# A change to a kernel

A Trainium2 kernel in raw Bass. Each change is traced through the code before it is run; then its result is given, and at the end why.

## The inputs

From the reference program:

~~~python
D_MODEL = 1024
BATCH = 1
SEQ = 256
DEPTH = 1
DEC_BATCH = 8
DEC_SEQ = 4
PAST_LEN = 256
PAGE_SIZE = 128
HEAD_DIM = 64
H_A = 8
HKV_A = 1
G_A = H_A // HKV_A
H_IDX = 8
D_IDX = 64
TOPK_A_MAX = 256
H_B = 8
HKV_B = 2
G_B = H_B // HKV_B
MOBA_BLOCK = 256
TOPK_B = 3
D_FF = 2752
ROPE_THETA = 10000.0
EPS = 1e-6
Q_BLOCK = 128
W_QA = H_A * HEAD_DIM
W_KA = HKV_A * HEAD_DIM
W_VA = HKV_A * HEAD_DIM
W_QI = H_IDX * D_IDX
W_KI = D_IDX
W_WI = H_IDX
W_QB = H_B * HEAD_DIM
W_KB = HKV_B * HEAD_DIM
W_VB = HKV_B * HEAD_DIM
N_IN = W_QA + W_KA + W_VA + W_QI + W_KI + W_WI + W_QB + W_KB + W_VB + 2 * D_MODEL
kernel_name = "hybrid_dsa_moba_macaron_step"
_drawn_inputs = setup_inputs
def setup_inputs(seed: int = 0) -> dict:
    key = jax.random.key(seed)
    ks = jax.random.split(key, 32)
    n_pages = PAST_LEN // PAGE_SIZE
    n_used = DEC_BATCH * n_pages
    n_pool = n_used + n_used // 4
    def nrm(k, shape, scale=1.0):
        return jax.random.normal(k, shape, jnp.float32) * scale
    def gain(k, shape):
        return 1.0 + 0.01 * jax.random.normal(k, shape, jnp.float32)
    page_table = jax.random.permutation(ks[7], n_pool)[:n_used].reshape(DEC_BATCH, n_pages).astype(jnp.int32)
    return {
        "x_prompt": nrm(ks[0], (BATCH, SEQ, D_MODEL)),
        "x_sample": nrm(ks[1], (DEC_BATCH, DEC_SEQ, D_MODEL)),
        "cache_k_a": nrm(ks[2], (DEPTH, n_pool, PAGE_SIZE, HKV_A, HEAD_DIM)),
        "cache_v_a": nrm(ks[3], (DEPTH, n_pool, PAGE_SIZE, HKV_A, HEAD_DIM)),
        "cache_kidx_a": nrm(ks[4], (DEPTH, n_pool, PAGE_SIZE, D_IDX)),
        "cache_k_b": nrm(ks[5], (DEPTH, n_pool, PAGE_SIZE, HKV_B, HEAD_DIM)),
        "cache_v_b": nrm(ks[6], (DEPTH, n_pool, PAGE_SIZE, HKV_B, HEAD_DIM)),
        "page_table": page_table,
        "ffn1_norm": gain(ks[8], (DEPTH, D_MODEL)),
        "ffn1_w_in": nrm(ks[9], (DEPTH, D_MODEL, 2 * D_FF), D_MODEL ** -0.5),
        "ffn1_w_out": nrm(ks[10], (DEPTH, D_FF, D_MODEL), D_FF ** -0.5),
        "mix_norm": gain(ks[11], (DEPTH, D_MODEL)),
        "w_in": nrm(ks[12], (DEPTH, D_MODEL, N_IN), D_MODEL ** -0.5),
        "q_norm_a": gain(ks[13], (DEPTH, HEAD_DIM)),
        "k_norm_a": gain(ks[14], (DEPTH, HEAD_DIM)),
        "q_norm_b": gain(ks[15], (DEPTH, HEAD_DIM)),
        "k_norm_b": gain(ks[16], (DEPTH, HEAD_DIM)),
        "gate_bias": nrm(ks[17], (DEPTH, 2 * D_MODEL), 0.01),
        "w_up_a": nrm(ks[18], (DEPTH, H_A * HEAD_DIM, D_MODEL), (H_A * HEAD_DIM) ** -0.5),
        "w_up_b": nrm(ks[19], (DEPTH, H_B * HEAD_DIM, D_MODEL), (H_B * HEAD_DIM) ** -0.5),
        "w_out": nrm(ks[20], (DEPTH, D_MODEL, D_MODEL), D_MODEL ** -0.5),
        "ffn2_norm": gain(ks[21], (DEPTH, D_MODEL)),
        "ffn2_w_in": nrm(ks[22], (DEPTH, D_MODEL, 2 * D_FF), D_MODEL ** -0.5),
        "ffn2_w_out": nrm(ks[23], (DEPTH, D_FF, D_MODEL), D_FF ** -0.5),
    }
def setup_inputs(seed=0):
    import zlib
    import numpy as np
    out = dict(_drawn_inputs(seed))
    spreads = {}
    factors = {'ffn1_norm': 7.722,
     'mix_norm': 4.898,
     'q_norm_a': 52.953,
     'k_norm_a': 32.371,
     'q_norm_b': 56.998,
     'k_norm_b': 22.032,
     'gate_bias': 64.0,
     'ffn2_norm': 42.088}
    for name, (base, spread) in spreads.items():
        noise = np.random.default_rng([zlib.crc32(name.encode()), seed]).standard_normal(out[name].shape)
        drawn = base * np.exp(spread * noise) if base else spread * noise
        out[name] = __import__('jax').numpy.asarray(drawn.astype(out[name].dtype))
    for name, factor in factors.items():
        out[name] = (out[name] * factor).astype(out[name].dtype)
    return out
~~~

## The kernel

This version passes the check below. Parts that the changes do not touch are left out, as marked.

~~~python
from contextlib import ExitStack
import numpy as np
import concourse.bass as bass
from concourse import mybir
F32 = mybir.dt.float32
F32R = mybir.dt.float32r
BF16 = mybir.dt.bfloat16
I32 = mybir.dt.int32
ALU = mybir.AluOpType
ACT = mybir.ActivationFunctionType
AX = mybir.AxisListType.X
P = 128
EPS = 1e-6
ROPE_THETA = 10000.0
NEG = -float(2.0 ** 100)
TAKEN = -3.0e38
TAKEN_LIMIT = -2.0e38
NP_TOK, N_SEQ, N_NEW = 256, 8, 4
NS_TOK = N_SEQ * N_NEW
N = NP_TOK + NS_TOK
PAST = 256
PAGE = 128
NPG = PAST // PAGE
HD = 64
HEADS = 8
TOPK_PROMPT = NP_TOK // 4
TOPK_SAMPLE = (PAST + N_NEW) // 4
NK_S = PAST + NS_TOK
D = 1024
KB = D // P
DFF = 2752
FB = -(-DFF // P)
FTAIL = DFF - (FB - 1) * P
TC = 256
NR, NU = 3, 4
AHEAD = NU
C_ID, C_SWAP, C_BLK, C_ONE = 0, P, 2 * P, 3 * P
C_COS, C_SIN = 4 * P, 4 * P + N
C_CAUSAL = C_SIN + N
C_MASKS = C_CAUSAL + 2 * P
C_EXP = C_MASKS + NK_S
C_EXPT = C_EXP + 2 * P
C_HSEL = C_EXPT + 2 * NS_TOK
C_ALL = C_HSEL + HEADS
def shape_constants():
# ... lines 46 to 48 left out
    pos = np.concatenate([np.arange(NP_TOK), np.tile(PAST + np.arange(N_NEW), N_SEQ)]).astype(np.float32)
    ang = (pos[None, :] * inv[:, None]).astype(np.float32)
    c[:, C_COS:C_COS + N] = np.tile(np.cos(ang), (4, 1))
    c[:, C_SIN:C_SIN + N] = np.tile(np.concatenate([-np.sin(ang), np.sin(ang)]), (2, 1))
# ... lines 53 to 69 left out
def weight_plan():
    tiles, units, first = [], [], {}
    def ffn(f):
        first[f"G{f}"] = len(tiles), len(units)
        w = f"ffn{f}_w_in"
        for t in range(FB // 2):
            width = min(TC, DFF - TC * t)
            n = len(tiles)
            for c0 in (0, DFF):
                tiles.append([(0, P, 0, KB, 0, width, w, 0, c0 + TC * t)])
            for m in range(2):
                for g in range(2):
                    units.append((n + g, m * P, min(P, width - m * P), KB))
        first[f"D{f}"] = len(tiles), len(units)
        w = f"ffn{f}_w_out"
        for c in range(D // TC):
            for k0 in range(0, FB, KB):
                kb = min(KB, FB - k0)
                n = len(tiles)
                full = kb - (k0 + kb == FB)
                tiles.append([(0, P, 0, full, 0, TC, w, k0 * P, c * TC)])
                if full < kb:
                    tiles[-1].append((0, FTAIL, full, 1, 0, TC, w, (FB - 1) * P, c * TC))
                units.extend((n, m * P, P, kb) for m in range(2))
    def one(*cols):
        tiles.append([(0, P, 0, KB, a, w, "w_in", 0, s) for a, w, s in cols])
    ffn(1)
    first["P"] = len(tiles), len(units)
# ... lines 98 to 111 left out
    at = lambda m, a: [(a + qbh[2 * m + s][0], HD, qbh[2 * m + s][2]) for s in range(2)]
# ... lines 113 to 136 left out
U_QI, U_KA, U_KI, U_KB, U_VB, U_VW, U_QB, U_QA, U_GATE, U_END = 0, 4, 5, 6, 7, 8, 9, 13, 17, 33
NORMED = [U_KA, U_KB] + list(range(U_QB, U_QA + 4))
LAST_QUERY = {U_KB: 0, U_QB + 3: 1, U_QA + 3: 2}
ROTATED = [u for u in range(U_GATE) if u not in (U_VB, U_VW)]
GAIN_OF = {U_KA: 41, U_KB: 43} | {u: 42 for u in range(U_QB, U_QB + 4)} | {u: 40 for u in range(U_QA, U_QA + 4)}
GAIN_ROWS = 44
IDX, MOBA, DSA = 0, 1, 2
N_STEPS = 24
STEPS_OF_SLOT = {12 + i: [2 * i, 2 * i + 1] for i in range(4)} | {u: [u - 9] for u in range(17, U_END)}
KEY_SLOTS = {u: (2 * u - 2, 2 * u - 1) for u in range(1, 7)}
TOK_SLOT = 11
ROT_DELAY = 3
CHORE_SLOT, CHORES_PER_SLOT = 18, 3
def step_kind(m):
    kind, a = divmod(m, 8)
    return (kind, 1, a) if a < 4 else (kind, 0, a - 4) if a < 6 else (kind, 2, a - 6)
def step_heads(form, i):
    return (i // 2, [2 * (i % 2), 2 * (i % 2) + 1], 2 * P) if form == 1 else (i, [0, 1, 2, 3], P)
def out_group(m):
    kind, form, i = step_kind(m)
    g = (kind - 1) * 3 + {1: 0, 0: 1, 2: 2}[form]
    return g, i == {1: 3, 0: 1, 2: 1}[form]
def build(nc, a, o):
    tiles, units, first = weight_plan()
# ... lines 161 to 168 left out
    with ctx:
        sems = {}
        def sem(name):
            sems[name] = ctx.enter_context(nc.semaphore(name))
            return sems[name]
        here = [-(-nc.sbuf_base // 128) * 128]
        def sb(name, shape, dt=F32, at=None):
            size = int(np.prod(shape[1:])) * (2 if dt == BF16 else 4)
            where = here[0] if at is None else at
            t = nc.alloc_sbuf_tensor_at(name, shape, dt, offset=where)
            if at is None:
                here[0] += -(-size // 32) * 32
            return t, where
        def new(name, shape, dt=F32):
            return sb(name, shape, dt)[0]
        raw = new("raw", [P, NR, KB, TC])
        whi = new("whi", [P, NU, KB, P], F32R)
        wlo = new("wlo", [P, NU, KB, P], F32R)
# ... lines 187 to 189 left out
        hhi, at_h = sb("hhi", [P, FB, N], F32R)
        hlo = new("hlo", [P, FB, N], F32R)
        blk = lambda i: at_h + i * N * 4
        xtok, _ = sb("xtok", [P, 3, D], at=at_h)
        qi, _ = sb("qi", [P, 4, N], at=blk(0))
        qb, _ = sb("qb", [P, 4, N], at=blk(4))
        qa, _ = sb("qa", [P, 4, N], at=blk(8))
        bhi, _ = sb("bhi", [P, 4, N], F32R, at=blk(0))
        blo, _ = sb("blo", [P, 4, N], F32R, at=blk(12))
        ahi, _ = sb("ahi", [P, 4, N], F32R, at=blk(4))
        alo, _ = sb("alo", [P, 4, N], F32R, at=blk(16))
        gates, _ = sb("gates", [P, 16, N], at=blk(20))
        kv, _ = sb("kv", [P, 5, N], at=blk(36))
        roots, _ = sb("roots", [P, 2, N], at=blk(41))
        masksb, _ = sb("masksb", [NS_TOK, NK_S], BF16, at=blk(43))
        expb, _ = sb("expb", [NS_TOK, 2 * P], BF16, at=blk(43) + 2 * NK_S)
        kt, at_kt = sb("kt", [P, 3, N_SEQ, PAST])
        ytok, _ = sb("ytok", [P, 3, D], at=at_kt)
        mhi, _ = sb("mhi", [P, KB, N], F32R, at=blk(36))
        mlo, _ = sb("mlo", [P, KB, N], F32R, at=at_kt)
# ... lines 210 to 216 left out
        tmp = new("tmp", [P, 2, 1, N])
        act_tmp = new("act_tmp", [P, 2, 1, N])
        rms, ssq = act_tmp[:, 0, 0, :], act_tmp[:, 1, 0, :]
        rstd = new("rstd", [P, N])
        sq_block = (act_tmp[:, 0, 0, :], rstd[:, :])
        eps_col = new("eps_col", [P, 16])
# ... lines 223 to 225 left out
        rows, _ = sb("rows", [GAIN_ROWS, P], at=at_att)
# ... lines 227 to 247 left out
        ps = [ctx.enter_context(nc.psum_tensor(f"ps{i}", [P, 512], F32)) for i in range(8)]
        zloc = ([qi[:, i, :] for i in range(4)] + [kv[:, i, :] for i in range(5)]
                + [qb[:, i, :] for i in range(4)] + [qa[:, i, :] for i in range(4)])
        KT_OF = {IDX: 0, MOBA: 1, DSA: 2}
        Q_OF = {IDX: qi, MOBA: qb, DSA: qa}
        K_OF = {IDX: kv[:, 1, :], MOBA: kv[:, 2, :], DSA: kv[:, 0, :]}
        c_ = lambda at, n, rows_=P: cst[0:rows_, at:at + n]
        raw_in = [sem(f"raw_in{i}") for i in range(NR)]
        up_b_done, a_gated, b_gated, x_rest_in = [sem(s) for s in "up_b_done a_gated b_gated x_rest_in".split()]
        (const_in, consts_in, x_in, rows_in, ptab_in, pages_in, out_done, gains_T, gains_ready, scaled_gains, masks_ready,
         xT_done, x_ready, squares_ready, ms_done, root_ready, rstd_ready, scaled, n_hi, n_lo,
         w_hi, w_lo, unit_done, gate_scaled, up_scaled, silu_done, pair_free, prod_ready, h_hi, h_lo, down_evac, keysT_done, keysT_act, keysT_dve,
# ... lines 260 to 270 left out
        LOOP_TILES, LOOP_UNITS, LOOP_PAIRS = 6, 12, 6
        G_LOOPS = FB // 2 // 3
        G_HEAD = 2
        D_LOOPS = D // TC // 2
        FIRST_SPLITS = {4: (0,), 7: (1,), 8: (2, 3)}
        MS_AFTER = (2, 1)
        MS_BANK = (7, 0, 7)
        BANKS_FREE = 3
        DOWN_FREE = 3
        UP_A_BANK = (0, 1, 4, 5)
        UP_B_BANK = (7, 6, 2, 3)
        KEYS_BANK = (3, 0)
        def landed_per_turn(n):
            return landed[n + LOOP_TILES] - landed[n]
        def keys_of(g):
            return kt[:, g // 4, :, :].rearrange("p b k -> p (b k)")[:, (g % 4) * 512:(g % 4 + 1) * 512]
        def index_among(u, those):
            return those.index(u)
        def sample_columns(ap, kind, s):
            order = "p (b s m t) -> p s m b t" if kind == MOBA else "p (b m s t) -> p s m b t"
            return ap.rearrange(order, b=N_SEQ, m=4, s=2, t=N_NEW)[:, s]
        def z_bank(u):
            return (6, 7, 1, 2)[u] if u < 4 else 6 + u % 2
        def last_of_bank(u):
            return u - 2 if u >= 6 else u - 4
        def out_views(t, bank, kind, form):
            if form < 2:
                return [(t[:, :, form * P:(form + 1) * P], bank[:, :].rearrange("p (m q) -> p m q", m=4))]
            halves = [slice(s * HD, (s + 1) * HD) for s in range(2)]
            return [(t[h, :, NP_TOK:N].rearrange("p m (b t) -> p m b t", t=N_NEW),
                     sample_columns(bank[h, 0:2 * P], kind, s)) for s, h in enumerate(halves)]
        block = ctx.enter_context(nc.Block())
        @block.sync
        def _(sp):
            def load(n, it=None, turns=1):
                if n >= NR:
                    free = max(tile_split[n - NR + LOOP_TILES * i] - LOOP_UNITS * i for i in range(turns))
                    free = free if it is None else free + LOOP_UNITS * it
                    sp.wait_ge(w_hi, free)
                    sp.wait_ge(w_lo, free)
                for p0, np_, k0, nk, c0, w, name, r0, s0 in tiles[n]:
                    src = a[name][r0:r0 + nk * np_, :]
                    if it is None:
                        src = src[:, s0:s0 + w]
                    else:
                        step = tiles[n + LOOP_TILES][0][8] - tiles[n][0][8]
                        src = src[:, bass.ds(it * step + s0, w)]
                    sp.dma_start(raw[p0:p0 + np_, n % NR, k0:k0 + nk, c0:c0 + w],
                                 src.rearrange("(k p) c -> p k c", p=np_)).then_inc(raw_in[n % NR], 16)
            sp.dma_start(xtok[0:NS_TOK, 2, :], a["x_sample"].rearrange("b t d -> (b t) d")).then_inc(x_in, 16)
            for cols, x_part_in in ((slice(0, D // 2), x_in), (slice(D // 2, D), x_rest_in)):
                sp.dma_start(xtok[:, 0:2, cols], a["x_prompt"].rearrange("b (t p) d -> p (b t) d", p=P)[:, :, cols])\
                    .then_inc(x_part_in, 16)
            for f in (1, 2):
                g0, d0 = first[f"G{f}"][0], first[f"D{f}"][0]
                for n in range(LOOP_TILES):
                    load(g0 + n)
                with sp.Fori(0, G_LOOPS - 1) as it:
                    for n in range(LOOP_TILES):
                        load(g0 + LOOP_TILES + n, it, G_LOOPS - 1)
                for n in range(G_LOOPS * LOOP_TILES, 2 * (FB // 2)):
                    load(g0 + n)
                with sp.Fori(0, D_LOOPS) as it:
                    for n in range(LOOP_TILES):
                        load(d0 + n, it, D_LOOPS)
                if f == 1:
                    for n in range(first["P"][0], first["G2"][0]):
                        load(n)
            yp, ys = o["y_prompt"].rearrange("b (t p) d -> p (b t) d", p=P), o["y_sample"].rearrange("b t d -> (b t) d")
            for k0, k1 in ((0, 4), (4, 6), (6, KB)):
                sp.wait_ge(y_ready, k1)
                cols = slice(k0 * P, k1 * P)
                sp.dma_start(yp[:, :, cols], ytok[:, 0:2, cols]).then_inc(out_done, 16)
                sp.dma_start(ys[:, cols], ytok[0:NS_TOK, 2, cols]).then_inc(out_done, 16)
            sp.wait_ge(out_done, 16 * 16)
        @block.gpsimd
        def _(pool):
            pool_ops = [0]
            def squares(r, ready, base):
                n = pool_ops[0]
                for k in range(KB + 1):
                    if k < KB:
# ... lines 353 to 355 left out
                        dst = sq_block[k % 2] if k else ssq
                        nc.gpsimd.tensor_tensor(dst, x[:, k, :], x[:, k, :], ALU.mult).then_inc(pool_chain, 1)
                    if k >= 2:
                        pool.wait_ge(pool_chain, n + 2 * k - 2)
# ... lines 360 to 362 left out
            squares(0, x_ready, 0)
            nc.gpsimd.dma_start(ptab[:], a["page_table"].rearrange("a b -> (a b)")[None, :]).then_inc(ptab_in, 16)
            pool.wait_ge(ptab_in, 16)
            n_pool = a["cache_k_a"].shape[1]
# ... lines 367 to 381 left out
            def sample_queries(kind):
                if kind == IDX:
                    pool.wait_ge(keysT_done, 12)
                    nc.gpsimd.memset(qz[:], 0.0).then_inc(qz_zero, 1)
                    pool.wait_ge(qz_zero, 1)
                for s in range(2):
                    half = slice(s * HD, (s + 1) * HD)
                    dst = sample_columns(qz[half, kind, :], kind, s)
                    src = Q_OF[kind][half, :, NP_TOK:N].rearrange("p m (b t) -> p m b t", t=N_NEW)
                    nc.gpsimd.tensor_copy(dst, src).then_inc(qz_ready, 1)
                    pool.wait_ge(qz_ready, 2 * kind + s + 1)
            def weigh(m):
                kind, form, i = step_kind(m)
                nh, w = {1: (2, 2 * P), 0: (4, P), 2: (1, NK_S)}[form]
                pool.wait_ge(rinv_ready, m - 7)
                pool.wait_ge(soft_done, m + 1)
                pv = probs[:, m % 2, 0:nh * w].rearrange("p (h k) -> p h k", h=nh)
                r = rinv[:, 4 * m:4 * m + nh].unsqueeze(2).to_broadcast([P, nh, w])
                nc.gpsimd.tensor_tensor(pv, pv, r, ALU.mult).then_inc(probs_ready, 1)
# ... lines 401 to 431 left out
        def _(act):
            act.dma_start(cst[:, 0:P], a["constants"][:, 0:P]).then_inc(const_in, 16)
            act.dma_start(rows[:], a["gain_rows"]).then_inc(rows_in, 16)
            def split_hi(v, it=0):
                n, c0, w, nk = units[v]
                step = 0 if isinstance(it, int) else landed_per_turn(n)
                act.wait_ge(raw_in[n % NR], landed[n] + step * it)
                if v >= NU:
                    act.wait_ge(unit_done, v - NU + 1 + LOOP_UNITS * it)
                nc.scalar.activation(whi[:, v % NU, 0:nk, 0:w], raw[:, n % NR, 0:nk, c0:c0 + w], ACT.Copy)\
                    .then_inc(w_hi, 1)
            preloads = [0]
            def preload(function):
                c = 5 + preloads[0]
                preloads[0] += 1
                nc.scalar.activation(eps_col[:, c:c + 1], eps_col[:, 0:1], function)
            def root(r):
                act.wait_ge(ms_done, r + 1)
                nc.scalar.activation(rms, ps[MS_BANK[r]][:, 0:N], ACT.Sqrt, bias=eps_col[:, 0:1]).then_inc(root_ready, 1)
            def norm_hi(r, k, it=0):
                act.wait_ge(scaled, KB * r + k + 1 + 4 * it)
                at = slice(k, k + 1) if isinstance(it, int) else bass.ds(4 * it + k, 1)
                nc.scalar.activation(nhi[:, at, :], tmp[:, k % 2, :, :], ACT.Copy).then_inc(n_hi, 1)
            for k in range(KB + 1):
                if k < KB:
# ... lines 457 to 463 left out
                    act.dma_start(cst[:, P:], a["constants"][:, P:]).then_inc(consts_in, 16)
            act.wait_ge(masks_ready, 1)
            def pair(f, p, it=0):
                v = first[f"G{f}"][1] + 2 * p + 1
                gp = (f - 1) * FB + p
                w = units[v][2]
                if p == 0:
                    split_hi(v - 1 + AHEAD)
                    split_hi(v + AHEAD)
                    preload(ACT.Sqrt)
                    root(0 if f == 1 else 2)
                    preload(ACT.Silu)
                act.wait_ge(gate_scaled, gp + 1 + LOOP_PAIRS * it)
                nc.scalar.activation(act_tmp[0:w, p % 2, 0, :], act_tmp[0:w, p % 2, 0, :], ACT.Silu).then_inc(silu_done, 1)
                if p:
                    split_hi(v - 1 + AHEAD, it)
                    split_hi(v + AHEAD, it)
                act.wait_ge(prod_ready, gp + 1 + LOOP_PAIRS * it)
                at = slice(p, p + 1) if isinstance(it, int) else bass.ds(LOOP_PAIRS * it + p, 1)
                nc.scalar.activation(hhi[0:w, at, :], tmp[0:w, p % 2, :, :], ACT.Copy).then_inc(h_hi, 1)
            def gate_up(f):
                for p in range(G_HEAD):
                    pair(f, p)
                with act.Fori(0, G_LOOPS) as it:
                    for p in range(G_HEAD, G_HEAD + LOOP_PAIRS):
                        pair(f, p, it)
                for p in range(G_HEAD + G_LOOPS * LOOP_PAIRS, FB):
                    pair(f, p)
            def down_turn(it):
                v0 = first["D1"][1]
                for j in range(LOOP_UNITS):
                    if j % 6 >= 4:
                        norm_hi(1, 2 * (j // 6) + j % 6 - 4, it)
                    split_hi(v0 + j + AHEAD, it)
# ... lines 498 to 534 left out
            def outputs_hi(m):
                if 8 <= m - 2 < N_STEPS and out_group(m - 2)[1]:
                    g = out_group(m - 2)[0]
                    kind, form, _ = step_kind(m - 2)
                    act.wait_ge(pv_done, m - 2 - 8 + 1)
                    dst_t = bhi if kind == MOBA else ahi
                    for dst, src in out_views(dst_t, ps[5 - g % 2], kind, form):
                        ins = nc.scalar.activation(dst, src, ACT.Copy)
                    ins.then_inc(out_hi, 1)
            for u in range(U_END):
# ... lines 545 to 548 left out
                if u == TOK_SLOT:
# ... lines 550 to 554 left out
                    for name, c0, w in (("k_a", 0, 64), ("kidx", 64, 64), ("k_b", 128, 128), ("v_b", 256, 128), ("v_a", 384, 64)):
                        act.dma_start(o[f"new_{name}_p"], tok[:, 0:2, c0:c0 + w]).then_inc(out_done, 16)
                        act.dma_start(o[f"new_{name}_s"], tok[0:NS_TOK, 2, c0:c0 + w]).then_inc(out_done, 16)
                split_hi(vp + u + AHEAD)
                for m in STEPS_OF_SLOT.get(u, []):
# ... lines 560 to 563 left out
                if u - 1 in NORMED:
                    i = index_among(u - 1, NORMED)
                    act.wait_ge(zms_done, i + 1)
                    if i >= 2:
                        act.wait_ge(zn_ready, i - 1)
                    nc.scalar.activation(roots[:, i % 2, :], ps[5][:, 0:N], ACT.Sqrt, bias=eps_col[:, 0:1]).then_inc(zroot_ready, 1)
                    if i == len(NORMED) - 1:
                        preload(ACT.Exp)
                if u in NORMED:
# ... lines 573 to 575 left out
                    if i >= 2:
                        act.wait_ge(zms_done, i - 1)
                    nc.scalar.activation(act_tmp[:, i % 2, 0, :], z, ACT.Square).then_inc(zsq_ready, 1)
                    act.wait_ge(zsq_ready, i + 1)
                    nc.scalar.activation(z, z, ACT.Copy, scale=gains[:, GAIN_OF[u]:GAIN_OF[u] + 1]).then_inc(zg_ready, 1)
# ... lines 581 to 589 left out
            def gate(j):
                for b in (j, 8 + j):
                    act.wait_ge(z_ready, U_GATE + b + 1)
                    nc.scalar.activation(gates[:, b, :], gates[:, b, :], ACT.Sigmoid,
                                         bias=gains[:, 24 + b:25 + b]).then_inc(sig_ready, 1)
# ... lines 595 to 600 left out
            for j in range(8):
                split_hi(vu + j + AHEAD)
                act.wait_ge(m_scaled, j + 1)
                nc.scalar.activation(mhi[:, j, :], tmp[:, j % 2, 0, :], ACT.Copy).then_inc(m_hi, 1)
                if j < 4:
                    gate(j + 4)
# ... lines 607 to 616 left out
        def _(dve):
            chained = [0]
            def link(ins):
                chained[0] += 1
                ins.then_inc(dve_chain, 1)
                dve.wait_ge(dve_chain, chained[0])
            def split_lo(v, it=0):
                n, c0, w, nk = units[v]
                dve.wait_ge(w_hi, v + 1 + LOOP_UNITS * it)
                nc.vector.tensor_tensor(wlo[:, v % NU, 0:nk, 0:w], raw[:, n % NR, 0:nk, c0:c0 + w],
                                        whi[:, v % NU, 0:nk, 0:w].bitcast(F32), ALU.subtract).then_inc(w_lo, 1)
            nc.vector.memset(eps_col[:, 0:1], EPS).then_inc(masks_ready, 1)
            nc.vector.memset(eps_col[:, 1:2], 0.0).then_inc(pair_free, BANKS_FREE)
            nc.vector.memset(eps_col[:, 2:3], 0.0).then_inc(down_evac, DOWN_FREE)
            dve.wait_ge(gains_T, 1)
            nc.vector.tensor_copy(gains[:], ps[0][:, 0:GAIN_ROWS]).then_inc(gains_ready, 1)
            dve.wait_ge(gains_ready, 1)
            for c in (40, 42):
                nc.vector.tensor_scalar(gains[:, c:c + 1], gains[:, c:c + 1], HD ** -0.5, None, ALU.mult).then_inc(scaled_gains, 1)
            def scale(r, k, ready, base, it=0):
                dve.wait_ge(ready, base + k + 1 + 4 * it)
                if isinstance(it, int):
                    at, g = slice(k, k + 1), slice(8 * r + k, 8 * r + k + 1)
                    if k >= 2:
                        dve.wait_ge(n_lo, KB * r + k - 1)
                else:
                    at, g = bass.ds(4 * it + k, 1), bass.ds(4 * it + 8 * r + k, 1)
                    dve.wait_ge(n_lo, KB * r + k - 1 + 4 * it)
                nc.vector.tensor_scalar(tmp[:, k % 2, :, :], x[:, at, :], gains[:, g], None, ALU.mult).then_inc(scaled, 1)
            def norm_lo(r, k, it=0):
                dve.wait_ge(n_hi, KB * r + k + 1 + 4 * it)
                at = slice(k, k + 1) if isinstance(it, int) else bass.ds(4 * it + k, 1)
                nc.vector.tensor_tensor(nlo[:, at, :], tmp[:, k % 2, :, :], nhi[:, at, :].bitcast(F32),
                                        ALU.subtract).then_inc(n_lo, 1)
            def inverse_rms(r):
                dve.wait_ge(root_ready, r + 1)
                link(nc.vector.reciprocal(rstd[:], rms))
# ... lines 654 to 661 left out
            nc.vector.tensor_copy(idb[:], c_(C_ID, P)).then_inc(masks_ready, 1)
            nc.vector.tensor_copy(causalb[:], c_(C_CAUSAL, 2 * P)).then_inc(masks_ready, 1)
            def pair(f, p, it=0):
                v = first[f"G{f}"][1] + 2 * p + 1
                gp = (f - 1) * FB + p
                w = units[v][2]
                if p == 0:
                    split_lo(v - 1 + AHEAD)
                    split_lo(v + AHEAD)
                    inverse_rms(0 if f == 1 else 2)
                dve.wait_ge(unit_done, v + 1 + LOOP_UNITS * it)
                nc.vector.tensor_tensor(act_tmp[0:w, p % 2, 0, :], ps[2 * (p % 3)][0:w, 0:N], rstd[0:w, :],
                                        ALU.mult).then_inc(gate_scaled, 1)
                if gp >= 2:
                    dve.wait_ge(h_lo, gp - 1 + LOOP_PAIRS * it)
                nc.vector.tensor_tensor(tmp[0:w, p % 2, 0, :], ps[2 * (p % 3) + 1][0:w, 0:N], rstd[0:w, :],
                                        ALU.mult).then_inc(pair_free, 1)
                if p:
                    split_lo(v - 1 + AHEAD, it)
                dve.wait_ge(silu_done, gp + 1 + LOOP_PAIRS * it)
                dve.wait_ge(pair_free, gp + 1 + BANKS_FREE + LOOP_PAIRS * it)
                nc.vector.tensor_tensor(tmp[0:w, p % 2, 0, :], act_tmp[0:w, p % 2, 0, :], tmp[0:w, p % 2, 0, :],
                                        ALU.mult).then_inc(prod_ready, 1)
                if p:
                    split_lo(v + AHEAD, it)
                dve.wait_ge(h_hi, gp + 1 + LOOP_PAIRS * it)
                at = slice(p, p + 1) if isinstance(it, int) else bass.ds(LOOP_PAIRS * it + p, 1)
                nc.vector.tensor_tensor(hlo[0:w, at, :], tmp[0:w, p % 2, :, :], hhi[0:w, at, :].bitcast(F32),
                                        ALU.subtract).then_inc(h_lo, 1)
            def gate_up(f):
                for p in range(G_HEAD):
                    pair(f, p)
                with dve.Fori(0, G_LOOPS) as it:
                    for p in range(G_HEAD, G_HEAD + LOOP_PAIRS):
                        pair(f, p, it)
                for p in range(G_HEAD + G_LOOPS * LOOP_PAIRS, FB):
                    pair(f, p)
            def down_turn(f, it, q0=0):
                v0 = first[f"D{f}"][1] + 6 * q0
                for j in range(LOOP_UNITS):
                    q, i = divmod(j, 6)
                    if i >= 4:
                        m = i - 4
                        dve.wait_ge(unit_done, v0 + j + 1 + LOOP_UNITS * it)
                        k = 2 * (q0 + q) + m
                        xk = x[:, k:k + 1, :] if isinstance(it, int) else x[:, bass.ds(4 * it + k, 1), :]
                        bank = ps[(6, 4)[q % 2] + m]
                        nc.vector.scalar_tensor_tensor(xk, bank[:, 0:N].unsqueeze(1), 0.5, xk, ALU.mult, ALU.add)\
                            .then_inc(down_evac, 1)
                        if f == 1:
                            scale(1, k, down_evac, DOWN_FREE, it)
                            norm_lo(1, k, it)
                    if f == 1 and i == 4:
                        continue
                    if f == 1 and i == 5:
                        split_lo(v0 + j - 1 + AHEAD, it)
                    if v0 + j + AHEAD < len(units):
                        split_lo(v0 + j + AHEAD, it)
                    if f == 2 and i == 2 and q0 + q:
                        for k in (2 * (q0 + q) - 2, 2 * (q0 + q) - 1):
                            y_out(k)
# ... lines 723 to 728 left out
            def top_k(work, rounds, final, mask, kind_final):
                r = work.shape[0]
                def one_round(n):
                    link(nc.vector.max(best[0:r, :], work[:]))
                    if n == rounds - 1 and kind_final:
                        link(nc.vector.memset(best[0:r, kind_final:8], TAKEN))
                    link(nc.vector.match_replace(work[:], best[0:r, :], work[:], TAKEN))
                def finish():
                    link(nc.vector.tensor_scalar(work[:], work[:], TAKEN_LIMIT, NEG, ALU.is_gt, ALU.mult))
                    nc.vector.tensor_tensor(final[:], work[:], mask, ALU.add).then_inc(sel_ready, 1)
                return [lambda n=n: one_round(n) for n in range(rounds)] + [finish]
# ... lines 740 to 742 left out
            def attend(m):
                if 8 <= m < N_STEPS:
                    kind, form, i = step_kind(m)
                    nh, w = {1: (2, 2 * P), 0: (4, P), 2: (1, NK_S)}[form]
                    dve.wait_ge(logits_done, m + 1)
                    nc.vector.tensor_reduce(nmax[:, 4 * m:4 * m + nh], ps[m % 2][:, 0:nh * w].rearrange("p (h k) -> p h k", h=nh),
                                            AX, ALU.max, negate=True).then_inc(max_done, 1)
                if m == 8:
                    dve.wait_ge(score_ps, 2)
                    nc.vector.tensor_tensor(acc_s[:], ps[3][0:NS_TOK, 0:NK_S], c_(C_MASKS, NK_S, NS_TOK), ALU.add)\
                        .then_inc(score_ready, 1)
                    dve.wait_ge(score_ready, 1)
# ... lines 755 to 775 left out
            def outputs_lo(m):
                if 8 <= m - 2 < N_STEPS and out_group(m - 2)[1]:
                    g = out_group(m - 2)[0]
                    kind, form, _ = step_kind(m - 2)
                    dve.wait_ge(out_hi, g + 1)
                    lo_t, hi_t = (blo, bhi) if kind == MOBA else (alo, ahi)
                    for (dst, src), (hi, _) in zip(out_views(lo_t, ps[5 - g % 2], kind, form),
                                                   out_views(hi_t, ps[5 - g % 2], kind, form)):
                        ins = nc.vector.tensor_tensor(dst, src, hi.bitcast(F32), ALU.subtract)
                    ins.then_inc(out_lo, 1)
            for u in range(U_END):
# ... lines 787 to 801 left out
                if u < U_GATE:
                    w = units[vp + u][2]
                    nc.vector.tensor_tensor(zloc[u][0:w], bank[0:w, 0:N], rstd[0:w, :], ALU.mult).then_inc(z_ready, 1)
                else:
                    nc.vector.tensor_tensor(gates[:, u - U_GATE, :], bank[:, 0:N], rstd[:], ALU.mult).then_inc(z_ready, 1)
                if u:
                    split_lo(vp + u + AHEAD)
# ... lines 809 to 841 left out
            def merged_lo(j):
                dve.wait_ge(m_hi, j + 1)
                nc.vector.tensor_tensor(mlo[:, j, :], tmp[:, j % 2, 0, :], mhi[:, j, :].bitcast(F32), ALU.subtract).then_inc(m_lo, 1)
            def gate_b(j):
                dve.wait_ge(sig_ready, 2 * j + 2)
                dve.wait_ge(up_b_done, j + 1)
                nc.vector.tensor_tensor(gates[:, 8 + j, :], gates[:, 8 + j, :], ps[UP_B_BANK[j % 4]][:, 0:N],
                                        ALU.mult).then_inc(b_gated, 1)
# ... lines 850 to 854 left out
            for j in range(8):
                dve.wait_ge(unit_done, vu + j + 1)
                nc.vector.tensor_tensor(gates[:, j, :], gates[:, j, :], ps[UP_A_BANK[j % 4]][:, 0:N],
                                        ALU.mult).then_inc(a_gated, 1)
                dve.wait_ge(a_gated, j + 1)
                dve.wait_ge(b_gated, j + 1)
                nc.vector.tensor_tensor(tmp[:, j % 2, 0, :], gates[:, j, :], gates[:, 8 + j, :], ALU.add).then_inc(m_scaled, 1)
                if j < 6:
                    split_lo(vu + j + AHEAD)
# ... lines 864 to 869 left out
            for j in range(8):
                dve.wait_ge(unit_done, vo + j + 1)
                nc.vector.tensor_tensor(x[:, j, :], ps[7 - j % 2][:, 0:N], x[:, j, :], ALU.add).then_inc(o_evac, 1)
                scale(2, j, o_evac, 0)
# ... lines 874 to 879 left out
            def y_out(k):
                dve.wait_ge(yT_done, k + 1)
                bank = ps[k % 2]
                nc.vector.tensor_copy(ytok[:, 0:2, k * P:(k + 1) * P], bank[:, 0:2 * P].rearrange("p (t c) -> p t c", t=2))
                nc.vector.tensor_copy(ytok[0:NS_TOK, 2, k * P:(k + 1) * P], bank[0:NS_TOK, 2 * P:3 * P]).then_inc(y_ready, 1)
            for turn in range(D_LOOPS):
                down_turn(2, 0, 2 * turn)
            for k in range(KB - 2, KB):
                y_out(k)
        @block.tensor
        def _(pe):
            def unit(v, out, xs, it=0, kl=None, start=True, stop=True, wait_x=None, done=None):
                n, c0, w, nk = units[v]
                pe.wait_ge(w_lo, v + 1 + LOOP_UNITS * it)
                ks = range(nk) if kl is None else kl
                for i, k in enumerate(ks):
                    if wait_x:
                        wait_x(k)
                    hi, lo, r = xs(k)
                    h, l = whi[0:r, v % NU, k, 0:w], wlo[0:r, v % NU, k, 0:w]
                    nc.tensor.matmul(out[0:w, 0:N], h, hi, start=start and i == 0, stop=False)
                    nc.tensor.matmul(out[0:w, 0:N], h, lo, start=False, stop=False)
                    ins = nc.tensor.matmul(out[0:w, 0:N], l, hi, start=False, stop=stop and i == len(ks) - 1)
                ins.then_inc(unit_done if done is None else done, 1)
            ident = c_(C_ID, P)
            pe.wait_ge(const_in, 16)
            pe.wait_ge(rows_in, 16)
            nc.tensor.transpose(ps[0][:, 0:GAIN_ROWS], rows[:], cst[0:GAIN_ROWS, C_ID:C_ID + GAIN_ROWS]).then_inc(gains_T, 1)
            for k in range(KB):
                if k == 0:
# ... lines 910 to 919 left out
            def mean_square(r):
                if r == 0:
                    pe.wait_ge(consts_in, 16)
                pe.wait_ge(squares_ready, r + 1)
                nc.tensor.matmul(ps[MS_BANK[r]][:, 0:N], c_(C_ONE, P), ssq, start=True, stop=True).then_inc(ms_done, 1)
            normed = lambda k: (nhi[:, k, :], nlo[:, k, :], P)
            def pair(f, p, it=0, r=None):
                v = first[f"G{f}"][1] + 2 * p
                pe.wait_ge(pair_free, (f - 1) * FB + p + 1 + LOOP_PAIRS * it)
                for g in range(2):
                    wait_x = (lambda k: pe.wait_ge(n_lo, KB * r + k + 1)) if r is not None and g == 0 else None
                    unit(v + g, ps[2 * (p % 3) + g], normed, it, wait_x=wait_x)
                    if p < G_HEAD and 2 * p + g == MS_AFTER[f - 1]:
                        mean_square((0, 2)[f - 1])
            def gate_up(f, r):
                for p in range(G_HEAD):
                    pair(f, p, r=r if p == 0 else None)
                with pe.Fori(0, G_LOOPS) as it:
                    for p in range(G_HEAD, G_HEAD + LOOP_PAIRS):
                        pair(f, p, it)
                for p in range(G_HEAD + G_LOOPS * LOOP_PAIRS, FB):
                    pair(f, p)
            def down_turn(f, it, q0=0, between=None):
                v = first[f"D{f}"][1] + 6 * q0
                for q in range(2):
                    pe.wait_ge(down_evac, KB * (f - 1) + 2 * (q0 + q) + DOWN_FREE - 2 + 4 * it)
                    for t in range(3):
                        pe.wait_ge(h_lo, (f - 1) * FB + min(FB, KB * (t + 1)))
                        for m in range(2):
                            xs = lambda k, t=t: (hhi[0:FTAIL if KB * t + k == FB - 1 else P, KB * t + k, :],
                                                 hlo[0:FTAIL if KB * t + k == FB - 1 else P, KB * t + k, :],
                                                 FTAIL if KB * t + k == FB - 1 else P)
                            unit(v + 6 * q + 2 * t + m, ps[(6, 4)[q] + m], xs, it, start=t == 0, stop=t == 2)
                        if between:
                            between(3 * q + t, it)
            def keys_T(g):
                if g == 0:
                    pe.wait_ge(pages_in, 16 * 7 * N_SEQ * NPG)
                if g == 1:
                    pe.wait_ge(root_ready, 2)
                if g >= 2:
                    pe.wait_ge((keysT_act, keysT_dve)[g % 2], g // 2)
                for j in range(4):
                    ins = nc.tensor.transpose(ps[KEYS_BANK[g % 2]][:, j * P:(j + 1) * P], kraw[:, g // 4, (g % 4) * 4 + j, :], ident)
                ins.then_inc(keysT_done, 1)
# ... lines 965 to 1010 left out
            def sample_scores():
                pe.wait_ge(wexp_ready, 2)
                for g in range(2):
                    pe.wait_ge(soft_done, 6 + g + 1)
                    nc.tensor.matmul(ps[3][0:NS_TOK, 0:NK_S], wexp[:, g, :], probs[:, g, 0:NK_S],
                                     start=g == 0, stop=g == 1).then_inc(score_ps, 1)
# ... lines 1017 to 1151 left out
            def y_T(k):
                pe.wait_ge(down_evac, DOWN_FREE + KB + k + 1)
                if k >= 2:
                    pe.wait_ge(y_ready, k - 1)
                for t in range(3):
                    r = P if t < 2 else NS_TOK
                    ins = nc.tensor.transpose(ps[k % 2][0:r, t * P:(t + 1) * P], x[:, k, t * P:t * P + r], ident)
                ins.then_inc(yT_done, 1)
            def y_T_before(q):
                for k in (2 * q - 2, 2 * q - 1):
                    y_T(k)
# ... lines 1163 to 1166 left out
INPUTS = ("x_prompt x_sample cache_k_a cache_v_a cache_kidx_a cache_k_b cache_v_b page_table ffn1_w_in "
          "ffn1_w_out w_in w_up_a w_up_b w_out ffn2_w_in ffn2_w_out").split()
WIDE_GAINS = "ffn1_norm mix_norm ffn2_norm gate_bias".split()
HEAD_GAINS = "q_norm_a k_norm_a q_norm_b k_norm_b".split()
LAYER_WEIGHTS = "ffn1_w_in ffn1_w_out w_in w_up_a w_up_b w_out ffn2_w_in ffn2_w_out".split()
def kernel(**inputs):
# ... lines 1173 to 1176 left out
    for name in INPUTS:
        v = np.ascontiguousarray(inputs[name])
        arrays[f"in_{name}"] = v
        a[name] = nc.dram_tensor(f"in_{name}", v.shape, mybir.dt.from_np(v.dtype), kind="ExternalInput").ap()
# ... lines 1181 to 1183 left out
    rows += [np.tile(np.asarray(inputs[n]).reshape(1, HD), (1, 2)) for n in HEAD_GAINS]
    arrays["in_gain_rows"] = np.ascontiguousarray(np.concatenate(rows))
    a["gain_rows"] = nc.dram_tensor("in_gain_rows", (GAIN_ROWS, P), F32, kind="ExternalInput").ap()
    arrays["in_constants"] = shape_constants()
    a["constants"] = nc.dram_tensor("in_constants", (P, C_ALL), F32, kind="ExternalInput").ap()
# ... lines 1189 to 1193 left out
    for name, shape in returned:
        t = nc.dram_tensor(f"out_{name}", shape, F32, kind="ExternalOutput").ap()
# ... lines 1196 to 1204 left out
~~~

## The check

Each version is built for the chip and then run in the instruction-level simulator with its race detector on. The run must end, and the outputs must be finite and agree with the reference within bounds. A version can fail by a data race, a semaphore race, a deadlock, NaN or inf, wrong values, a read of memory that it has not written, or a refusal by the build. The simulator fills memory that was never written with NaN and refuses most reads of bytes that still belong to an earlier tile.

## Change 1, to the kernel above

~~~diff
--- before.py
+++ after.py
@@ -72,14 +72,19 @@
     def ffn(f):
         first[f"G{f}"] = len(tiles), len(units)
         w = f"ffn{f}_w_in"
-        for t in range(FB // 2):
-            width = min(TC, DFF - TC * t)
+        for t in range(FB // 2 - 1):
             n = len(tiles)
             for c0 in (0, DFF):
-                tiles.append([(0, P, 0, KB, 0, width, w, 0, c0 + TC * t)])
+                tiles.append([(0, P, 0, KB, 0, TC, w, 0, c0 + TC * t)])
             for m in range(2):
                 for g in range(2):
-                    units.append((n + g, m * P, min(P, width - m * P), KB))
+                    units.append((n + g, m * P, P, KB))
+        n = len(tiles)
+        for c0, width in (((FB - 2) * P, P), ((FB - 1) * P, FTAIL)):
+            tiles.append([(0, P, 0, KB, 0, 2 * width, w, 0, (c0, c0 + width))])
+        for m in range(2):
+            for g in range(2):
+                units.append((n + g, m * P, P, KB))
         first[f"D{f}"] = len(tiles), len(units)
         w = f"ffn{f}_w_out"
         for c in range(D // TC):
@@ -89,7 +94,7 @@
                 full = kb - (k0 + kb == FB)
                 tiles.append([(0, P, 0, full, 0, TC, w, k0 * P, c * TC)])
                 if full < kb:
-                    tiles[-1].append((0, FTAIL, full, 1, 0, TC, w, (FB - 1) * P, c * TC))
+                    tiles[-1] += [(s * FTAIL, FTAIL, full, 1, 0, TC, w, (FB - 1) * P, c * TC) for s in range(2)]
                 units.extend((n, m * P, P, kb) for m in range(2))
     def one(*cols):
         tiles.append([(0, P, 0, KB, a, w, "w_in", 0, s) for a, w, s in cols])
@@ -146,7 +151,7 @@
 KEY_SLOTS = {u: (2 * u - 2, 2 * u - 1) for u in range(1, 7)}
 TOK_SLOT = 11
 ROT_DELAY = 3
-CHORE_SLOT, CHORES_PER_SLOT = 18, 3
+CHORE_SLOT, CHORES_PER_SLOT = 20, 3
 def step_kind(m):
     kind, a = divmod(m, 8)
     return (kind, 1, a) if a < 4 else (kind, 0, a - 4) if a < 6 else (kind, 2, a - 6)
@@ -253,6 +258,7 @@
         K_OF = {IDX: kv[:, 1, :], MOBA: kv[:, 2, :], DSA: kv[:, 0, :]}
         c_ = lambda at, n, rows_=P: cst[0:rows_, at:at + n]
         raw_in = [sem(f"raw_in{i}") for i in range(NR)]
+        tail_in = sem("tail_in")
         up_b_done, a_gated, b_gated, x_rest_in = [sem(s) for s in "up_b_done a_gated b_gated x_rest_in".split()]
         (const_in, consts_in, x_in, rows_in, ptab_in, pages_in, out_done, gains_T, gains_ready, scaled_gains, masks_ready,
          xT_done, x_ready, squares_ready, ms_done, root_ready, rstd_ready, scaled, n_hi, n_lo,
@@ -277,6 +283,7 @@
         MS_BANK = (7, 0, 7)
         BANKS_FREE = 3
         DOWN_FREE = 3
+        TAIL_IN = 33
         UP_A_BANK = (0, 1, 4, 5)
         UP_B_BANK = (7, 6, 2, 3)
         KEYS_BANK = (3, 0)
@@ -309,6 +316,11 @@
                     sp.wait_ge(w_hi, free)
                     sp.wait_ge(w_lo, free)
                 for p0, np_, k0, nk, c0, w, name, r0, s0 in tiles[n]:
+                    if isinstance(s0, tuple):
+                        for g, landed_sem in ((0, raw_in[n % NR]), (1, tail_in)):
+                            src = a[name][:, g * DFF + s0[0]:g * DFF + s0[1]].rearrange("(k p) c -> p k c", p=P)
+                            sp.dma_start(raw[:, n % NR, :, g * (w // 2):(g + 1) * (w // 2)], src).then_inc(landed_sem, 16)
+                        continue
                     src = a[name][r0:r0 + nk * np_, :]
                     if it is None:
                         src = src[:, s0:s0 + w]
@@ -466,7 +478,7 @@
             def pair(f, p, it=0):
                 v = first[f"G{f}"][1] + 2 * p + 1
                 gp = (f - 1) * FB + p
-                w = units[v][2]
+                w = P if p < FB - 1 else FTAIL
                 if p == 0:
                     split_hi(v - 1 + AHEAD)
                     split_hi(v + AHEAD)
@@ -477,6 +489,8 @@
                 nc.scalar.activation(act_tmp[0:w, p % 2, 0, :], act_tmp[0:w, p % 2, 0, :], ACT.Silu).then_inc(silu_done, 1)
                 if p:
                     split_hi(v - 1 + AHEAD, it)
+                    if p == LOOP_PAIRS:
+                        act.wait_ge(tail_in, 32 * (f - 1) + 1 + 32 * it)
                     split_hi(v + AHEAD, it)
                 act.wait_ge(prod_ready, gp + 1 + LOOP_PAIRS * it)
                 at = slice(p, p + 1) if isinstance(it, int) else bass.ds(LOOP_PAIRS * it + p, 1)
@@ -628,6 +642,7 @@
             nc.vector.memset(eps_col[:, 0:1], EPS).then_inc(masks_ready, 1)
             nc.vector.memset(eps_col[:, 1:2], 0.0).then_inc(pair_free, BANKS_FREE)
             nc.vector.memset(eps_col[:, 2:3], 0.0).then_inc(down_evac, DOWN_FREE)
+            nc.vector.memset(eps_col[:, 3:4], 0.0).then_inc(tail_in, TAIL_IN)
             dve.wait_ge(gains_T, 1)
             nc.vector.tensor_copy(gains[:], ps[0][:, 0:GAIN_ROWS]).then_inc(gains_ready, 1)
             dve.wait_ge(gains_ready, 1)
@@ -664,17 +679,19 @@
             def pair(f, p, it=0):
                 v = first[f"G{f}"][1] + 2 * p + 1
                 gp = (f - 1) * FB + p
-                w = units[v][2]
+                bank, up_bank, w, up = ps[2 * (p % 3)], ps[2 * (p % 3) + 1], P, slice(0, P)
+                if p == FB - 1:
+                    up_bank, w, up = bank, FTAIL, slice(FTAIL, 2 * FTAIL)
                 if p == 0:
                     split_lo(v - 1 + AHEAD)
                     split_lo(v + AHEAD)
                     inverse_rms(0 if f == 1 else 2)
-                dve.wait_ge(unit_done, v + 1 + LOOP_UNITS * it)
-                nc.vector.tensor_tensor(act_tmp[0:w, p % 2, 0, :], ps[2 * (p % 3)][0:w, 0:N], rstd[0:w, :],
+                dve.wait_ge(unit_done, v + 1 + LOOP_UNITS * it if p != FB - 2 else v + 3)
+                nc.vector.tensor_tensor(act_tmp[0:w, p % 2, 0, :], bank[0:w, 0:N], rstd[0:w, :],
                                         ALU.mult).then_inc(gate_scaled, 1)
                 if gp >= 2:
                     dve.wait_ge(h_lo, gp - 1 + LOOP_PAIRS * it)
-                nc.vector.tensor_tensor(tmp[0:w, p % 2, 0, :], ps[2 * (p % 3) + 1][0:w, 0:N], rstd[0:w, :],
+                nc.vector.tensor_tensor(tmp[0:w, p % 2, 0, :], up_bank[up, 0:N], rstd[up, :],
                                         ALU.mult).then_inc(pair_free, 1)
                 if p:
                     split_lo(v - 1 + AHEAD, it)
@@ -686,7 +703,8 @@
                     split_lo(v + AHEAD, it)
                 dve.wait_ge(h_hi, gp + 1 + LOOP_PAIRS * it)
                 at = slice(p, p + 1) if isinstance(it, int) else bass.ds(LOOP_PAIRS * it + p, 1)
-                nc.vector.tensor_tensor(hlo[0:w, at, :], tmp[0:w, p % 2, :, :], hhi[0:w, at, :].bitcast(F32),
+                dst = hlo[:, at, :] if p < FB - 1 else hhi[FTAIL:2 * FTAIL, at, :]
+                nc.vector.tensor_tensor(dst, tmp[0:w, p % 2, :, :], hhi[0:w, at, :].bitcast(F32),
                                         ALU.subtract).then_inc(h_lo, 1)
             def gate_up(f):
                 for p in range(G_HEAD):
@@ -888,7 +906,7 @@
                 y_out(k)
         @block.tensor
         def _(pe):
-            def unit(v, out, xs, it=0, kl=None, start=True, stop=True, wait_x=None, done=None):
+            def unit(v, out, xs, it=0, kl=None, start=True, stop=True, wait_x=None, done=None, count=1):
                 n, c0, w, nk = units[v]
                 pe.wait_ge(w_lo, v + 1 + LOOP_UNITS * it)
                 ks = range(nk) if kl is None else kl
@@ -899,8 +917,14 @@
                     h, l = whi[0:r, v % NU, k, 0:w], wlo[0:r, v % NU, k, 0:w]
                     nc.tensor.matmul(out[0:w, 0:N], h, hi, start=start and i == 0, stop=False)
                     nc.tensor.matmul(out[0:w, 0:N], h, lo, start=False, stop=False)
-                    ins = nc.tensor.matmul(out[0:w, 0:N], l, hi, start=False, stop=stop and i == len(ks) - 1)
-                ins.then_inc(unit_done if done is None else done, 1)
+                    ins = nc.tensor.matmul(out[0:w, 0:N], l, hi, start=False, stop=stop and done is not False and i == len(ks) - 1)
+                if done is not False:
+                    ins.then_inc(unit_done if done is None else done, count)
+            def tail_block(v, out):
+                n, _, _, nk = units[v]
+                nc.tensor.matmul(out[:, 0:N], whi[:, v % NU, nk - 1, :], hhi[:, FB - 1, :], start=False, stop=False)
+                nc.tensor.matmul(out[:, 0:N], wlo[0:FTAIL, v % NU, nk - 1, :], hhi[0:FTAIL, FB - 1, :],
+                                 start=False, stop=True).then_inc(unit_done, 1)
             ident = c_(C_ID, P)
             pe.wait_ge(const_in, 16)
             pe.wait_ge(rows_in, 16)
@@ -937,8 +961,11 @@
                 with pe.Fori(0, G_LOOPS) as it:
                     for p in range(G_HEAD, G_HEAD + LOOP_PAIRS):
                         pair(f, p, it)
-                for p in range(G_HEAD + G_LOOPS * LOOP_PAIRS, FB):
-                    pair(f, p)
+                v = first[f"G{f}"][1] + 2 * (FB - 2)
+                for i, (p, g) in enumerate(((FB - 2, 0), (FB - 1, 0), (FB - 2, 1))):
+                    if g == 0:
+                        pe.wait_ge(pair_free, (f - 1) * FB + p + 1)
+                    unit(v + i, ps[2 * (p % 3) + g], normed, count=1 if i < 2 else 2)
             def down_turn(f, it, q0=0, between=None):
                 v = first[f"D{f}"][1] + 6 * q0
                 for q in range(2):
@@ -946,10 +973,11 @@
                     for t in range(3):
                         pe.wait_ge(h_lo, (f - 1) * FB + min(FB, KB * (t + 1)))
                         for m in range(2):
-                            xs = lambda k, t=t: (hhi[0:FTAIL if KB * t + k == FB - 1 else P, KB * t + k, :],
-                                                 hlo[0:FTAIL if KB * t + k == FB - 1 else P, KB * t + k, :],
-                                                 FTAIL if KB * t + k == FB - 1 else P)
-                            unit(v + 6 * q + 2 * t + m, ps[(6, 4)[q] + m], xs, it, start=t == 0, stop=t == 2)
+                            hidden = lambda k, t=t: (hhi[:, KB * t + k, :], hlo[:, KB * t + k, :], P)
+                            unit(v + 6 * q + 2 * t + m, ps[(6, 4)[q] + m], hidden, it, start=t == 0, stop=t == 2,
+                                 kl=range(KB if t < 2 else FB - 1 - 2 * KB), done=None if t < 2 else False)
+                            if t == 2:
+                                tail_block(v + 6 * q + 2 * t + m, ps[(6, 4)[q] + m])
                         if between:
                             between(3 * q + t, it)
             def keys_T(g):
~~~

### Trace

1. The hunks, in order.
- `weight_plan`: the last two gate/up tiles of each ffn become mixed tiles whose `s0` is a tuple; their units become 128 wide.
- Down tiles: the 64 tail rows are loaded twice, at partitions 0 and 64.
- `CHORE_SLOT` goes from 18 to 20.
- `tail_in` and `TAIL_IN = 33` are new.
- `load`: a tuple branch issues two DMAs, one on `raw_in`, one on `tail_in`.
- ACT `pair`: new `w`, and a wait on `tail_in`.
- DVE: a memset of `eps_col[:, 3:4]` adds 33 to `tail_in`; `pair` takes new banks and partitions and a new destination in `hhi`.
- PE: `unit` gains `count` and `done=False`; `tail_block` is new; the last two pairs become three units; `down_turn` uses `hidden`.

2. Tile layout. FB = 22, FTAIL = 64, and each ffn has 22 gate/up tiles. The loop makes tiles 0 to 19. Tile 20 holds gate columns 2560:2688 in raw 0:128 and up columns 2560:2688 in 128:256. Tile 21 holds gate 2688:2752 in raw 0:64 and up 2688:2752 in 64:128. The units are 40 = (20, 0), 41 = (21, 0), 42 = (20, 128), 43 = (21, 128). Tile and unit counts, and the unit-to-tile mapping, match the old ones.

3. Do the looped loads ever meet a tuple? The loop loads tiles 6 to 17, with `step` from `tiles[n + LOOP_TILES]` up to 17. Tiles 18 to 21 are loaded with `it` None. No tuple enters the step arithmetic.

4. Landing counts. A tuple tile is one entry and adds 16 to `raw_in`; the third down tile of each column group now has three entries and three DMAs. The computation of `landed` and `tile_split` is not printed. Each mixed tile posts one increment on `raw_in`, in step with its single entry.

5. Does each split wait for its bytes? Unit 40 needs the gate half of tile 20, on `raw_in`. ACT splits units 40 and 41 at pair 18 (p = 6, it = 2), since v = 37 and AHEAD = 4. Between them stands `act.wait_ge(tail_in, 32 * (f - 1) + 1 + 32 * it)`. For f = 1 the values are 1, 33, 65; the seed is 33 and the two tail DMAs make 65. For f = 2 they are 33, 65, 97, and 33 + 64 = 97. Thus unit 41 and the later unit 42 see both up halves. A partial 16 cannot pass, as the value needs the full count of both DMAs, which the Trainium skill on DMA asks for.

6. Can a different increment meet the early waits? Tile 20's load waits `w_hi` and `w_lo` for tile 17's splits, about 36, which ACT reaches after its wait of 33 at pair 12. The DVE seed precedes every `w_lo` increment. So waits 1 and 33 in ffn 1 are met by the seed alone. The skill's DMA page does advise a dedicated semaphore that is 0 at first DMA use; `tail_in` breaks that advice, being 33. The count is still exact, since the seed is ordered before the DMAs; builder enforcement is not shown and stays as residual risk.

7. Can the wait at pair 18 deadlock? Tile 21 needs tile 18's last split, unit 38, made at pair 17 by ACT and DVE. Both finish without ACT's pair 18. It closes.

8. Unit 43 is never multiplied, yet it is split. Its raw columns 128:256 of tile 21's slot hold tile 18's data, written and waited for on the same `raw_in`. The read is of old finite bytes. The next load of that slot waits for tile 21's splits.

9. Unit counts at the end. PE runs 40 into ps[4], 41 into ps[0], 42 into ps[5]; `unit_done` goes 41, 42, 44. DVE pair 20 waits v + 3 = 44, pair 21 waits 44. `pair_free` 21 and 22 free ps[4], ps[5] and ps[0] from pairs 17 and 18. Unit 42 needs `w_lo` 43, made in pair 19, so no cycle arises.

10. Does skipping unit 43 lose an ordering? `split_hi(47)` overwrites whi slot 3, which `split_lo(43)` reads. Formerly `unit_done` 44 implied `w_lo` 44; now it implies 43 only. ACT first waits `gate_scaled` for pair 21, and that DVE instruction stands after `split_lo(43)`, issued in pair 19, with waits on DVE's own `pair_free` between. VectorE is strict FIFO by the Trainium skill's TensorE page, and those waits on later DVE completions, pair 20's `pair_free` among them, stand between. The slot is ordered. In wlo, unit 43's slot is only overwritten by DVE itself, behind those same waits.

11. Pair 21 operands. Gate is ps[0][0:64], up is ps[0][64:128] times `rstd[64:128]`, output `tmp[0:64]`. One input is PSUM, one SBUF, both starting at 64. `rstd` has all 128 rows equal because the mean-square matmul uses `c_(C_ONE, P)`. The residual reads `tmp[0:64]` and `hhi[0:64]`, both SBUF at partition 0, and writes `hhi[64:128, 21]`. The skill's VectorE page models input and output start quadrants separately and restricts only unequal SBUF inputs. Start partitions are multiples of 32. Shapes are [64, 1, N] on both sides.

12. Down products. `hidden` covers k = 0 to 4 for t = 2, blocks 16 to 20, all 128 partitions written. `tail_block` uses `nk - 1` = 5: the first matmul gives w_hi·h_hi from the top half plus w_hi·h_lo from the bottom, the second w_lo·h_hi on 64 rows. These are the former three products. `hlo[:, 21]` is no longer read. `h_lo` at 22 covers the new `hhi` write. `start` stays false and `unit_done` gains one per unit, so the twelve per turn hold.

13. Aliasing of `hhi` block 21: it is `gates[:, 1]`. Its new upper-half write in ffn 2 is by DVE, which consumed the gates itself and then waited for `m_hi`, which ACT raises after waiting for `m_scaled`, and ACT's sigmoid preceded that through `sig_ready`. In ffn 1, PE's reads finish through `unit_done` before gates are written.

14. `CHORE_SLOT` 20. Slots 20 to 32 give 39 places. Two prompt lists of 9 plus one sample list of 10 would be 28, ending in slot 29; the sample steps of DSA fall in slots 31 and 32. The list's order and the waits around it are not printed, so this delay cannot be fully closed.

15. Weighing. No failure follows from the printed lines. The riskiest new access is the up half read by splits 41 and 42, closed by the `tail_in` wait at 65 and 97; next come the shifted write to `hhi[64:128]`, closed by `h_lo`, and the seeded DMA semaphore. The forecast is a pass, with the chore delay as the main unseen risk.

Verdict before the run: it passes the check (chance of passing: 77 in 100).

### Result

The version passed the check.

## Why change 1 passed

A near version failed with a semaphore race:

~~~text
SemaphoreRace: Activation (I-1094) waits for semaphore $102 raw_in2 >= 112, which can be met by SP (I-197) (incremented it to 112) and also by SP (I-198) (incremented it to 128): on hardware the wait may pass after either.
~~~

From that version to this one (the hunks that bear on the fault; 9 others are left out):

~~~diff
--- before.py
+++ after.py
@@ -80,8 +80,10 @@
                 for g in range(2):
                     units.append((n + g, m * P, P, KB))
+        n = len(tiles)
         for c0, width in (((FB - 2) * P, P), ((FB - 1) * P, FTAIL)):
-            n = len(tiles)
-            tiles.append([(0, P, 0, KB, g * width, width, w, 0, g * DFF + c0) for g in range(2)])
-            units.extend((n, m * P, P, KB) for m in range(2 * width // P))
+            tiles.append([(0, P, 0, KB, 0, 2 * width, w, 0, (c0, c0 + width))])
+        for m in range(2):
+            for g in range(2):
+                units.append((n + g, m * P, P, KB))
         first[f"D{f}"] = len(tiles), len(units)
         w = f"ffn{f}_w_out"
@@ -257,4 +259,5 @@
         c_ = lambda at, n, rows_=P: cst[0:rows_, at:at + n]
         raw_in = [sem(f"raw_in{i}") for i in range(NR)]
+        tail_in = sem("tail_in")
         up_b_done, a_gated, b_gated, x_rest_in = [sem(s) for s in "up_b_done a_gated b_gated x_rest_in".split()]
         (const_in, consts_in, x_in, rows_in, ptab_in, pages_in, out_done, gains_T, gains_ready, scaled_gains, masks_ready,
@@ -281,4 +284,5 @@
         BANKS_FREE = 3
         DOWN_FREE = 3
+        TAIL_IN = 33
         UP_A_BANK = (0, 1, 4, 5)
         UP_B_BANK = (7, 6, 2, 3)
@@ -315,4 +317,9 @@
                     sp.wait_ge(w_lo, free)
                 for p0, np_, k0, nk, c0, w, name, r0, s0 in tiles[n]:
+                    if isinstance(s0, tuple):
+                        for g, landed_sem in ((0, raw_in[n % NR]), (1, tail_in)):
+                            src = a[name][:, g * DFF + s0[0]:g * DFF + s0[1]].rearrange("(k p) c -> p k c", p=P)
+                            sp.dma_start(raw[:, n % NR, :, g * (w // 2):(g + 1) * (w // 2)], src).then_inc(landed_sem, 16)
+                        continue
                     src = a[name][r0:r0 + nk * np_, :]
                     if it is None:
@@ -481,7 +488,8 @@
                 act.wait_ge(gate_scaled, gp + 1 + LOOP_PAIRS * it)
                 nc.scalar.activation(act_tmp[0:w, p % 2, 0, :], act_tmp[0:w, p % 2, 0, :], ACT.Silu).then_inc(silu_done, 1)
-                if 0 < p < FB - 1:
+                if p:
                     split_hi(v - 1 + AHEAD, it)
-                if p:
+                    if p == LOOP_PAIRS:
+                        act.wait_ge(tail_in, 32 * (f - 1) + 1 + 32 * it)
                     split_hi(v + AHEAD, it)
                 act.wait_ge(prod_ready, gp + 1 + LOOP_PAIRS * it)
@@ -635,4 +643,5 @@
             nc.vector.memset(eps_col[:, 1:2], 0.0).then_inc(pair_free, BANKS_FREE)
             nc.vector.memset(eps_col[:, 2:3], 0.0).then_inc(down_evac, DOWN_FREE)
+            nc.vector.memset(eps_col[:, 3:4], 0.0).then_inc(tail_in, TAIL_IN)
             dve.wait_ge(gains_T, 1)
             nc.vector.tensor_copy(gains[:], ps[0][:, 0:GAIN_ROWS]).then_inc(gains_ready, 1)
~~~

The place most likely to break is ACT's looped wait, `act.wait_ge(raw_in[n % NR], landed[n] + step * it)`. Inside `Fori`, unit 40 is waited for through the traced unit 16, tile 8. With 16 per earlier tile, that gives 48 + 32·2 = 112 on raw_in2. The formula is linear, so tile 20 must add exactly 16 after the 96 of tiles 2, 5, 8, 11, 14 and 17.

The near version gave tile 20 two entries, so two DMAs on raw_in2 raised it to 112 and then 128. These are likely the message's I-197 and I-198, and the wait of 112 did not cover both halves.

Here the tuple branch posts the gate half on `raw_in[n % NR]` and the up half on `tail_in`. The wait `32 * (f - 1) + 1 + 32 * it` gives 1, 33, 65 in ffn 1 and 33, 65, 97 in ffn 2. The seed of 33 alone meets the waits of 1 and 33. The 65 needs both up DMAs of ffn 1 as well, so the second trip of ffn 2 finds it already reached, and 97 also needs both up DMAs of ffn 2.

The restored unit order also keeps unit 41 on tile 21, as the looped unit 17 on tile 9 implies. The near order put unit 41 on tile 20, so its loop likely addressed the wrong slot too (not run).

The deciding rule, one wait value meetable by different increments that nothing orders, comes from the message; the DMA skill page supports waiting for the full count.

The trace in hindsight. Step 5 decided it: it recounted `tail_in` as 65 and 97 and placed the wait before unit 41. Step 4 reached the key fact, one `raw_in` increment per mixed tile, but did not run the looped wait to 48 + 64 = 112, where the near version failed. Step 4 rested on the left-out computation of `landed`, and step 14 on the unprinted chore lists. The result settles, for the simulator, the doubts about the seeded semaphore and the later `CHORE_SLOT`; it settles nothing about the chip.

To carry over. When a tile served by a hardware loop gets a second DMA, evaluate the loop's linear wait at the last trip and check that it still equals the full count, and that the looped unit index still names the right tile.
